# A change to a kernel

A Trainium2 kernel in Tile. Each change is traced through the code before it is run; then its result is given, and at the end why.

## The inputs

From the reference program:

~~~python
D_MODEL = 1024
BATCH = 1
SEQ = 1024
DEPTH = 1
HEAD_DIM = 64
NSA_HEADS = 8
NSA_KV = 2
NSA_REP = NSA_HEADS // NSA_KV
RWKV_HEADS = 8
NSA_WIDTH = NSA_HEADS * HEAD_DIM
RWKV_WIDTH = RWKV_HEADS * HEAD_DIM
MIX_WIDTH = NSA_WIDTH + RWKV_WIDTH
KV_WIDTH = NSA_KV * HEAD_DIM
ROPE_DIM = HEAD_DIM // 4
ROPE_THETA = 500000.0
CMP_BLOCK = 32
CMP_STRIDE = 16
CMP_HIDDEN = 256
SEL_BLOCK = 64
SEL_TOPK = 8
WINDOW = 512
Q_BLOCK = 128
DECAY_RANK = 64
ICLR_RANK = 64
RWKV_SHIFT_WIDTH = 3 * RWKV_WIDTH + DECAY_RANK + ICLR_RANK
IN_SIZES = (NSA_WIDTH, KV_WIDTH, KV_WIDTH, KV_WIDTH, KV_WIDTH, KV_WIDTH, KV_WIDTH,
            3 * NSA_HEADS, NSA_WIDTH, RWKV_SHIFT_WIDTH, RWKV_WIDTH)
IN_WIDTH = sum(IN_SIZES)
SCALE = HEAD_DIM ** -0.5
RMS_EPS = 1e-6
GN_EPS = 64e-5
NEG_INF = -1e30
FORCE_BONUS = 1e3
kernel_name = "hymba_nsa_rwkv7_hybrid"
_drawn_inputs = setup_inputs
def setup_inputs(seed: int = 0) -> dict:
    key = jax.random.key(seed)
    ks = jax.random.split(key, 24)
    f32 = jnp.float32
    def nrm(k, shape, scale):
        return jax.random.normal(k, shape, f32) * scale
    L = DEPTH
    return {
        "x": nrm(ks[0], (BATCH, SEQ, D_MODEL), 1.0),
        "norm_g": 1.0 + nrm(ks[1], (L, D_MODEL), 0.05),
        "w_in": nrm(ks[2], (L, D_MODEL, IN_WIDTH), D_MODEL ** -0.5),
        "cmp_pos_k": nrm(ks[3], (L, CMP_BLOCK, HEAD_DIM), 0.1),
        "cmp_w1_k": nrm(ks[4], (L, CMP_BLOCK * HEAD_DIM, CMP_HIDDEN), (CMP_BLOCK * HEAD_DIM) ** -0.5),
        "cmp_w2_k": nrm(ks[5], (L, CMP_HIDDEN, HEAD_DIM), CMP_HIDDEN ** -0.5),
        "cmp_pos_v": nrm(ks[6], (L, CMP_BLOCK, HEAD_DIM), 0.1),
        "cmp_w1_v": nrm(ks[7], (L, CMP_BLOCK * HEAD_DIM, CMP_HIDDEN), (CMP_BLOCK * HEAD_DIM) ** -0.5),
        "cmp_w2_v": nrm(ks[8], (L, CMP_HIDDEN, HEAD_DIM), CMP_HIDDEN ** -0.5),
        "shift_mu": jax.random.uniform(ks[9], (L, RWKV_SHIFT_WIDTH), f32),
        "decay_w0": jax.random.uniform(ks[10], (L, RWKV_WIDTH), f32, -4.0, 1.0),
        "decay_up": nrm(ks[11], (L, DECAY_RANK, RWKV_WIDTH), 0.1 * DECAY_RANK ** -0.5),
        "iclr_a0": nrm(ks[12], (L, RWKV_WIDTH), 0.5),
        "iclr_up": nrm(ks[13], (L, ICLR_RANK, RWKV_WIDTH), 0.5 * ICLR_RANK ** -0.5),
        "k_k": 0.85 + nrm(ks[14], (L, RWKV_WIDTH), 0.05),
        "k_a": 1.0 + nrm(ks[15], (L, RWKV_WIDTH), 0.05),
        "r_k": nrm(ks[16], (L, RWKV_WIDTH), 0.1),
        "gn_w": 1.0 + nrm(ks[17], (L, RWKV_WIDTH), 0.05),
        "gn_b": nrm(ks[18], (L, RWKV_WIDTH), 0.02),
        "w_out": nrm(ks[19], (L, MIX_WIDTH, D_MODEL), MIX_WIDTH ** -0.5),
        "final_g": 1.0 + nrm(ks[20], (D_MODEL,), 0.05),
    }
def setup_inputs(seed=0):
    import zlib
    import numpy as np
    out = dict(_drawn_inputs(seed))
    spreads = {}
    factors = {'cmp_pos_k': 8.0,
     'cmp_w1_k': 3.713,
     'cmp_w2_k': 3.753,
     'cmp_pos_v': 6.011,
     'decay_up': 8.0,
     'k_k': 6.378,
     'k_a': 2.952,
     'gn_w': 3.099,
     'gn_b': 7.681}
    for name, (base, spread) in spreads.items():
        noise = np.random.default_rng([zlib.crc32(name.encode()), seed]).standard_normal(out[name].shape)
        drawn = base * np.exp(spread * noise) if base else spread * noise
        out[name] = __import__('jax').numpy.asarray(drawn.astype(out[name].dtype))
    for name, factor in factors.items():
        out[name] = (out[name] * factor).astype(out[name].dtype)
    return out
~~~

## The kernel

This version passes the check below. Parts that the changes do not touch are left out, as marked.

~~~python
import math
from contextlib import ExitStack
import numpy as np
import concourse.bass as bass
import concourse.tile as tile
from concourse import mybir
from concourse.masks import make_identity
FT = mybir.dt.float32
FR = mybir.dt.float32r
BF = mybir.dt.bfloat16
I32 = mybir.dt.int32
AF = mybir.ActivationFunctionType
OP = mybir.AluOpType
AX = mybir.AxisListType
PSUM = bass.MemoryType.PSUM
DRAM = bass.MemoryType.DRAM
S = 1024
D = 1024
NEG = -1e30
C_Q, C_KC, C_VC, C_KS, C_VS, C_KW, C_VW, C_GL, C_GN, C_R = (
    0, 512, 640, 768, 896, 1024, 1152, 1280, 1304, 1816)
C_K, C_V, C_WD, C_GR = 2328, 2840, 3352, 3480
DECAY = math.exp(-0.5)
def shape_constants():
# ... lines 25 to 27 left out
    half = 8
# ... lines 29 to 34 left out
    pair = np.tile(pair, (2, 1)).astype(f32)
    tri = np.where(p[None, :] > p[:, None], f32(NEG), f32(0))
    edge = np.where(p[None, :] <= p[:, None], f32(NEG), f32(0))
# ... lines 38 to 61 left out
M_PAIR, M_ONES, M_CEN, M_LANE, M_END = 0, 128, 256, 384, 640
L_CM, L_IMP, L_END = 512, 1024, 1097
def trunk_kernel(ctx, tc, x, norm_g, w_in, cmp_pos_k, cmp_w1_k, cmp_w2_k, cmp_pos_v, cmp_w1_v,
# ... lines 65 to 67 left out
    V, A, G, T = nc.vector, nc.scalar, nc.gpsimd, nc.tensor
    def plain(a):
        return a.bitcast(FT) if a.dtype == FR else a
    def dma(o, i):
        return nc.sync.dma_start(plain(o), plain(i))
    def show(name, ap):
        if dbg and name in dbg:
            dma(dbg[name], ap)
    def pool(stack, name, side=None, space=None, bufs=1):
        kw = dict(name=name, bufs=bufs, reuse_waits="tile")
        if side:
            kw["side"] = side
        if space:
            kw["space"] = space
        return stack.enter_context(tc.tile_pool(**kw))
    const = ctx.enter_context(tc.tile_pool(name="const", bufs=1, side="left"))
    small = ctx.enter_context(tc.tile_pool(name="small", bufs=2, side="left"))
    dram = ctx.enter_context(tc.tile_pool(name="dram", bufs=1, space=DRAM))
# ... lines 86 to 88 left out
    def psJ(name="pj"):
        return jps.tile([128, 512], FT, tag="J", name=name, bufs=2)
    def st(dt=FT, name="st"):
        return pj.tile([128, 512], dt, tag="st", name=name, bufs=3)
    def mm(o, l, r, start=True, stop=True):
        return T.matmul(o, l, r, start=start, stop=stop)
    ident = const.tile([128, 128], FT, name="ident")
    make_identity(nc, ident)
    mi = pj.tile([128, M_LANE - M_ONES], FT, name="mi")
    ones2 = mi[:, 0:128]
    center = mi[:, 128:256]
    pair01 = pj.tile([128, 128], BF, name="pair01")
    rst = pj.tile([128, 512], BF, name="rst")
    G.memset(rst, 1.0)
    G.memset(rst.rearrange("p (c t) -> p c t", t=64)[:, :, 0:1], 0.0)
    cols = const.tile([128, 80], FT, name="cols")
    NP = 73
# ... lines 106 to 119 left out
    dv = const.tile([128, 13 + 4 * 4], FT, name="dv")
    def prepare_constants(prow):
        p = psJ("pcol")
        T.transpose(p[:, :NP], prow[:NP, :], ident[:NP, :NP])
        V.tensor_copy(cols[:, :NP], p[:, :NP])
        V.tensor_scalar(dv[:, 0:13], cols[:, 0:13], -1.0, 1.0, op0=OP.mult, op1=OP.add)
        V.tensor_scalar(dv[:, 13:21], cols[:, 13:21], 0.5, None, op0=OP.mult)
        V.tensor_scalar(dv[:, 21:25], cols[:, 25:29], -0.5, 1.0, op0=OP.mult, op1=OP.add)
        V.tensor_scalar(dv[:, 25:29], cols[:, 25:29], 0.5, None, op0=OP.mult)
    def mu(i):
        return cols[:, i:i + 1]
    def omm(i):
        return dv[:, i:i + 1]
    def hw0(f):
        return dv[:, 13 + f:14 + f]
    def ha0(f):
        return dv[:, 17 + f:18 + f]
    def kkc(f):
        return cols[:, 21 + f:22 + f]
    def ka1(f):
        return dv[:, 21 + f:22 + f]
    def ka2(f):
        return dv[:, 25 + f:26 + f]
    def rkc(f):
        return cols[:, 29 + f:30 + f]
    def gnw(f):
        return cols[:, 33 + f:34 + f]
    def gnb(f):
        return cols[:, 37 + f:38 + f]
    def rsqrt(pool, v, n, tag, wide=None):
        ii = pool.tile([128, n], I32, tag=tag + "i", name=tag + "i")
        y = pool.tile([128, n], FT, tag=tag + "y", name=tag + "y")
        a = pool.tile([128, n], FT, tag=tag + "a", name=tag + "a")
        V.tensor_scalar(ii, v.bitcast(I32), 1, None, op0=OP.arith_shift_right)
        if n == 1:
            hv = pool.tile([128, 1], FT, tag=tag + "h", name=tag + "h")
# ... lines 156 to 170 left out
    dQ = dram.tile([512, S], FT, name="dQ")
    dU = dram.tile([128, 3, 512], FR, name="dU")
    dQH = dram.tile([512, S], FR, name="dQH")
    dQL = dram.tile([512, S], FR, name="dQL")
    dKH = [dram.tile([128, S], FR, name=f"dKH{b}") for b in range(2)]
    dKL = [dram.tile([128, S], FR, name=f"dKL{b}") for b in range(2)]
    dKC = [dram.tile([128, S], FT, name=f"dKC{b}") for b in range(2)]
    dKF = [dram.tile([128, S], FT, name=f"dKF{b}") for b in range(2)]
    dV = dram.tile([2, S, 128], FT, name="dV")
    dSG = dram.tile([4, 128, S], FT, name="dSG")
    dS = [dram.tile([128, 512], FT, name=f"dS{n}") for n in range(8)]
    dY = dram.tile([4, 128, S], FT, name="dY")
    dSR = dram.tile([4, 128, S], FT, name="dSR")
    hh = [pj.tile([128, 8, 512], FR, name=f"hh{i}") for i in range(2)]
    hl = [pj.tile([128, 8, 512], FR, name=f"hl{i}") for i in range(2)]
    wv = w_in.rearrange("l (k p) c -> p (l k) c", p=128)
    gt = const.tile([128, 8, 24], FT, name="gt")
    def start_stage():
        sp = pool(start_stack, "start", "right")
        sps = pool(start_stack, "startps", "right", PSUM)
        gb = sp.tile([128, D], FT, name="gb")
        xr = x.rearrange("b (n p) d -> (b n) p d", p=128)
        xts = [sp.tile([128, D], FT, name=f"x{t}") for t in range(8)]
# ... lines 194 to 198 left out
        for q in range(4):
            dma(xts[q + 1], xr[q + 1])
            raw = sp.tile([128, 2, 280], FT, name=f"vr{q}")
# ... lines 202 to 206 left out
        prow = sp.tile([80, 128], FT, name="prow")
        ups = [sp.tile([128, 512], FT, name=f"up{i}") for i in range(2)]
        pair = sp.tile([128, 128], FT, name="pair")
        load_constants(prow, ups, pair)
        for raw in raws:
            h_ = sp.tile([128, 2, 280], FR, tag="vh", name="vh", bufs=4)
            l_ = sp.tile([128, 2, 280], FR, tag="vl", name="vl", bufs=4)
# ... lines 214 to 218 left out
        for t in range(8):
            xt = xts[t]
            h = sp.tile([128, D], FT, tag="h", name="h", bufs=3)
            ss = small.tile([128, 2], FT, tag="ss", name="ss", bufs=3)
            vv = small.tile([128, 1], FT, tag="vv", name="vv", bufs=3)
# ... lines 224 to 233 left out
            p = sps.tile([128, 1024], FT, tag="ht", name="ht", bufs=2)
# ... lines 235 to 255 left out
        V.tensor_scalar(gt, gt, 0.5, 0.5, op0=OP.mult, op1=OP.add)
        up = sp.tile([128, 3, 512], FR, name="up")
# ... lines 258 to 262 left out
    def load_w(pieces, name, q):
        ks = slice(4 * q, 4 * q + 4)
        raw = pj.tile([128, 4, 128], FT, tag="wr", name=name + "r", bufs=1)
        for src, n, dst in pieces:
            dma(raw[:, :, dst:dst + n], wv[:, ks, src:src + n])
        wh = pj.tile([128, 4, 128], FR, tag="wh", name=name + "h", bufs=3)
        wl = pj.tile([128, 4, 128], FR, tag="wl", name=name + "l", bufs=3)
        A.activation(wh, raw, AF.Copy)
        V.tensor_tensor(wl, raw, wh.bitcast(FT), op=OP.subtract)
        return wh, wl
    class Group:
        def __init__(self, name, pieces, use):
            self.name, self.pieces, self.use, self.w = name, pieces, use, []
        def load(self, n):
            while len(self.w) < n:
                self.w.append(load_w(self.pieces, self.name, len(self.w)))
        def run(self):
            for half in range(2):
                p = psJ("p_" + self.name)
                for k in range(8):
                    wh, wl = (t[:, k % 4, :] for t in self.w[k // 4])
                    a, b = hh[half][:, k, :], hl[half][:, k, :]
                    mm(p, wh, a, start=(k == 0), stop=False)
                    yield
                    mm(p, wl, a, start=False, stop=False)
                    yield
                    mm(p, wh, b, start=False, stop=(k == 7))
                    if k == 7:
                        self.use(p, half)
                    yield
    class Filler:
        def __init__(self, groups):
            self.groups, self.at, self.gen = groups, -1, None
        def step(self, n):
# ... lines 297 to 310 left out
        def through(self, name):
            last = [g.name for g in self.groups].index(name)
            while self.at < last or (self.at == last and self.gen is not None):
                self.step(1)
    def shifted(i, outs):
        last = []
        def use(p, half):
            mt = pj.tile([128, 513], FT, tag="mt", name="mt", bufs=1)
            if half == 0:
                G.memset(mt[:, 0:1], 0.0)
            else:
                G.tensor_copy(mt[:, 0:1], last[0])
            A.activation(mt[:, 1:513], p, AF.Copy, scale=mu(i))
            if half == 0:
                last.append(small.tile([128, 1], FT, tag="last", name="last"))
                G.tensor_copy(last[0], mt[:, 512:513])
            V.scalar_tensor_tensor(outs[half], p, omm(i), mt[:, 0:512], op0=OP.mult, op1=OP.add)
        return use
    wS = pj.tile([128, S], FR, name="wS")
    aS = pj.tile([128, S], FR, name="aS")
    up_f = {}
    state = [None]
    HP = [slice(0, 64), slice(64, 128)]
    OP_ = [slice(64, 128), slice(0, 64)]
    def r2(name, bufs, shape=(128, 512), dt=FT):
        return rw.tile(list(shape), dt, tag=name, name=name, bufs=bufs)
    def e2(name, bufs, shape=(128, 512)):
        return re.tile(list(shape), FT, tag=name, name=name, bufs=bufs)
    def s2t():
        return e2("s2", 5)
    def psb1(tag, bufs=1):
        return lambda name: rps.tile([128, 512], FT, tag=tag, name=name, bufs=bufs)
    psE, psB, psN, psC, psY = psb1("E"), psb1("B", 2), psb1("N"), psb1("C"), psb1("Y")
    def v3(t, n=64):
        return t.rearrange("p (c t) -> p c t", t=n)
    def wkv_elementwise(n):
# ... lines 347 to 350 left out
        if hf == 0:
            up_f[f] = rw.tile([128, 3, 128], FR, tag="up", name="up", bufs=2)
# ... lines 353 to 358 left out
        A.activation(cum, p, AF.Tanh, bias=hw0(f), scale=0.5)
        G.tensor_scalar(cum, cum, -0.5 * DECAY, -0.5 * DECAY, op0=OP.mult, op1=OP.add)
        V.tensor_tensor_scan(cum, rst, cum, 0.0, op0=OP.mult, op1=OP.add)
        P = s2t()
        A.activation(P, cum, AF.Exp)
        iP = s2t()
        A.activation(iP, cum, AF.Exp, scale=-1.0)
# ... lines 366 to 370 left out
        A.activation(th, p, AF.Tanh, bias=ha0(f), scale=0.5)
        sq = s2t()
        A.activation(sq, k, AF.Square, scale=kkc(f))
# ... lines 374 to 377 left out
        ss = small.tile([128, 8], FT, tag="kss", name="kss")
# ... lines 379 to 386 left out
        V.scalar_tensor_tensor(kkn, k, kkc(f), pn, op0=OP.mult, op1=OP.mult)
# ... lines 388 to 393 left out
        V.scalar_tensor_tensor(kkn, th, 1.0, kkn, op0=OP.add, op1=OP.mult)
        V.scalar_tensor_tensor(bk[:, :, 0, :], kk3, 0.5, iP3, op0=OP.mult, op1=OP.mult)
        V.tensor_scalar(th, th, ka2(f), ka1(f), op0=OP.mult, op1=OP.add)
        G.tensor_tensor(th, th, k, op=OP.mult)
# ... lines 398 to 401 left out
        V.scalar_tensor_tensor(rk, r, rkc(f), th, op0=OP.mult, op1=OP.mult)
# ... lines 403 to 406 left out
        V.tensor_tensor(sv, p, v, op=OP.mult)
        dma(dS[n], sv)
        PC = small.tile([128, 8], FT, tag="PC", name="PC", bufs=4)
# ... lines 410 to 412 left out
    def wkv_products(n):
# ... lines 414 to 417 left out
        dA = dram.tile([2, 2, 8, 32, 32], FT, tag="dA", name="dA", bufs=2)
        dT = dram.tile([2, 2, 8, 32, 32], FT, tag="dT", name="dT", bufs=2)
# ... lines 420 to 506 left out
    def wkv_chain(n):
# ... lines 508 to 514 left out
        py = psY("py")
        for c in range(8):
            pc = psC("pc")
            o = slice(c * 64, c * 64 + 64)
            z = small.tile([128, 64], FT, tag="z", name="z", bufs=1)
            s0 = small.tile([128, 64], FT, tag="s0", name="s0")
# ... lines 521 to 539 left out
            elif u["hf"] == 0:
                st_ = small.tile([128, 64], FT, tag="st", name="st", bufs=1)
# ... lines 542 to 552 left out
    def wkv_norm(n):
# ... lines 554 to 558 left out
        vv = small.tile([128, 8], FT, tag="yss", name="yss")
# ... lines 560 to 568 left out
        V.tensor_tensor(y, y, pn, op=OP.mult)
        V.scalar_tensor_tensor(y, y, gnb(f), sv, op0=OP.add, op1=OP.add)
        dma(dY[f, :, hf * 512:hf * 512 + 512], y)
        yield
    def silu2(dst):
        def use(p, half):
            o = st(name="silu")
            A.activation(o, p, AF.Tanh, scale=0.5)
            V.scalar_tensor_tensor(o, o, 1.0, p, op0=OP.add, op1=OP.mult)
            dma(dst[:, half * 512:half * 512 + 512], o)
        return use
    def split_out(scale, dfull, dh, dl, rows0):
        def use(p, half):
            hs = slice(half * 512, half * 512 + 512)
            a, ah, al = st(FT, "spa"), st(FR, "sph"), st(FR, "spl")
            A.activation(a, p, AF.Copy, scale=scale)
            A.activation(ah, a, AF.Copy)
            V.tensor_tensor(al, a, ah.bitcast(FT), op=OP.subtract)
            dma(dfull[rows0:rows0 + 128, hs], a)
            for e in range(2):
                r = slice(e * 64 + 16, e * 64 + 64)
                o = slice(rows0 + e * 64 + 16, rows0 + e * 64 + 64)
                dma(dh[o, hs], ah[r, :])
                dma(dl[o, hs], al[r, :])
# ... lines 593 to 617 left out
    def compress(b, w1, w2):
# ... lines 619 to 625 left out
        w2t = cp.tile([128, 2, 64], FT, tag="w2", name="w2", bufs=1)
        dma(w2t, w2.rearrange("l (n p) d -> p (l n) d", p=128))
        s2 = cp.tile([128, 2, 126], FT, tag="cs2", name="cs2", bufs=1)
# ... lines 629 to 644 left out
        A.activation(s2, p2, AF.Tanh, scale=0.5)
        V.scalar_tensor_tensor(s2, s2, 1.0, p2, op0=OP.add, op1=OP.mult)
# ... lines 647 to 665 left out
    K1, K2, vt = {}, {}, []
    def load_keys(b):
        ag = aq.tile([104, 8, 128], FR, tag="q2", name="ag", bufs=3).bitcast(FT).rearrange(
            "p h t -> p (h t)")
        for g in range(2):
            gs = slice(g * 64, g * 64 + 64)
            k1 = ka.tile([128, S], FR, name=f"k1{b}{g}")
            for e in range(2):
                dma(k1[e * 64:e * 64 + 64, :], dKH[b][gs, :])
            K1[b, g] = k1
        dma(ag[64:104, :], aug[b])
        for g in range(2):
            gs = slice(g * 64, g * 64 + 64)
            k2 = ka.tile([104, S], FR, name=f"k2{b}{g}")
            dma(k2[0:64, :], dKL[b][gs, :])
            A.activation(k2[64:104, :], ag[64:104, :], AF.Copy)
            K2[b, g] = k2
        t = ka.tile([128, 8, 128], FT, name=f"vt{b}")
        dma(t, dV[b].rearrange("(n p) c -> p n c", p=128))
        vt.append(t)
    def load_queries(i, n):
        L = {"n": n}
        qs = slice(i * 128, i * 128 + 128)
        hv = dQH.rearrange("(h d) t -> d h t", d=64)[:, :, qs]
        lv = dQL.rearrange("(h d) t -> d h t", d=64)[:, :, qs]
        L["qt"] = h2("qt", 2, (128, 4, 128))
        dma(L["qt"], dQ.rearrange("(r p) t -> p r t", p=128)[:, :, qs])
        L["q1"] = aq.tile([128, 8, 128], FR, tag="q1", name="q1", bufs=2)
        dma(L["q1"][0:64], hv)
        dma(L["q1"][64:128], lv)
        for b in range(2):
            L["q2", b] = aq.tile([104, 8, 128], FR, tag="q2", name="q2", bufs=3)
            dma(L["q2", b][0:64], hv)
        return L
    def compressed(i, L):
        p = psM("pcs")
        mm(p, identb, cmb[:, i:i + 1, :].to_broadcast([128, 8, 64]), stop=False)
        for j in range(4):
            mm(p[:, j * 128:(j + 1) * 128], L["qt"][:, j, :],
               kcD[:, j // 2].rearrange("p e c -> p (e c)"), start=False, stop=(j == 3))
        m8 = sm.tile([128, 8], FT, tag="m8", name="m8")
        s8 = p.rearrange("p (h c) -> p h c", c=64)
        V.tensor_reduce(m8, s8, axis=AX.X, op=OP.max)
        pe = h2("pe", 1, (128, 8, 64))
        V.tensor_tensor(pe, s8, m8.unsqueeze(2).to_broadcast([128, 8, 64]), op=OP.subtract)
        A.activation(pe, pe, AF.Exp)
        z8 = sm.tile([128, 8], FT, tag="z8", name="z8")
        V.tensor_reduce(z8, pe, axis=AX.X, op=OP.add)
        V.reciprocal(z8, z8)
        if i == 0:
            V.tensor_scalar(z8, z8, row31, None, op0=OP.mult)
        gv = gt[:, i, :].rearrange("p (h b) -> p h b", b=3)[:, :, 0]
        pw = h2("pw", 1, (128, 4, 2, 64))
        if i >= 4:
            V.tensor_tensor(pe, pe, z8.unsqueeze(2).to_broadcast([128, 8, 64]), op=OP.mult)
            sp = sm.tile([128, 2, 68], FT, tag="sp", name="sp")
            V.memset(sp[:, :, 0:4], 0.0)
# ... lines 723 to 726 left out
            im = sm.tile([128, 2, 16], FT, tag="im", name="im")
            hf_ = sm.tile([128, 2, 16], FT, tag="imh", name="imh")
# ... lines 729 to 734 left out
            for g in range(2):
                t8 = sm.tile([128, 8], FT, tag="t8", name="t8")
                V.max(t8, im[:, g, :])
                sl = sm.tile([128, 16], FT, tag="sl", name="sl")
# ... lines 739 to 742 left out
        else:
            pg = sm.tile([128, 8], FT, tag="pg", name="pg")
            V.tensor_tensor(pg, gv, z8, op=OP.mult)
        V.tensor_tensor(pw.rearrange("p r g c -> p g r c"), pe.rearrange("p (g r) c -> p g r c", g=2),
                        pg.rearrange("p (g r) -> p g r", g=2).unsqueeze(3)
                        .to_broadcast([128, 2, 4, 64]), op=OP.mult)
        p = psM("pct")
        for r in range(4):
            T.transpose(p[:, r * 128:(r + 1) * 128], pw[:, r].rearrange("p g c -> p (g c)"), ident)
        pct = h2("pct", 1)
        A.activation(pct, p, AF.Copy)
        p = psM("poc")
        for g in range(2):
            gs = slice(g * 64, g * 64 + 64)
            mm(p[gs, :], vc[gs, :], pct[gs, :])
        L["oc"] = h2("oc", 2)
        A.activation(L["oc"], p, AF.Copy)
        show(f"oc{i}", L["oc"])
    def span(i, b):
        return 0 if b == 0 else max(0, i - 4)
    def row_max(i, b, L):
        k0 = span(i, b)
        nk = i + 1 - k0
        edge = b == 1 and i >= 4
        lo = k0 + 1 if edge else k0
        q1 = L["q1"]
        bm = sm.tile([128, 8, 16], FT, tag="bm", name="bm")
        for g in range(2):
            for kt, mask in ((i, TRI),) + (((k0, EDGE),) if edge else ()):
                p = psS("pd")
                mm(p, identb, maskb[:, mask:mask + 1, :].to_broadcast([128, 4, 128]), stop=False)
                for r in range(4):
                    mm(p[:, r * 128:(r + 1) * 128], q1[:, g * 4 + r, :],
                       K1[b, g][:, kt * 128:(kt + 1) * 128], start=False, stop=(r == 3))
                j = 2 * (kt - k0)
                V.tensor_reduce(bm[:, g * 4:g * 4 + 4, j:j + 2],
                                p.rearrange("p (r b c) -> p r b c", b=2, c=64), axis=AX.X, op=OP.max)
        for c0 in range(lo, i, 4):
            w = min(4, i - c0)
            n = 4 // w
            for h0 in range(0, 8, n):
                p = psS("ps")
                for h in range(h0, h0 + n):
                    mm(p[:, (h - h0) * w * 128:(h - h0 + 1) * w * 128], q1[:, h, :],
                       K1[b, h // 4][:, c0 * 128:(c0 + w) * 128])
                j = 2 * (c0 - k0)
                V.tensor_reduce(bm[:, h0:h0 + n, j:j + 2 * w],
                                p[:, :n * w * 128].rearrange("p (h b c) -> p h b c", h=n, c=64),
                                axis=AX.X, op=OP.max)
        nm = nmt[b][L["n"] % 2]
        if b == 0 and i < 4:
            G.memset(nm[:, 64:96], 0.0)
        if b == 0 and i >= 4:
            for g in range(2):
                v = bm[:, g * 4:g * 4 + 4, :2 * nk]
                V.tensor_tensor(v, v, nm[:, 64 + 16 * g:64 + 16 * g + 2 * nk].unsqueeze(1)
                                .to_broadcast([128, 4, 2 * nk]), op=OP.add)
        V.tensor_reduce(nm[:, 96:104], bm[:, :, :2 * nk], axis=AX.X, op=OP.max, negate=True)
        p = psM("pnm")
        T.transpose(p[:104, :128], nm, ident)
        V.tensor_tensor(L["q2", b][64:104], p[64:104, None, :128].to_broadcast([40, 8, 128]),
                        rowsel[64:104, :].unsqueeze(2).to_broadcast([40, 8, 128]), op=OP.mult)
    def branch(i, b, L):
        k0 = span(i, b)
        nk = i + 1 - k0
        po = psO("po")
        acc, first = [None, None], [None, None]
        for kt in range(nk):
            w = slice((k0 + kt) * 128, (k0 + kt + 1) * 128)
            mask = TRI_T if kt == nk - 1 else EDGE_T if b == 1 and i >= 4 and kt == 0 else None
            pr = []
            for g in range(2):
                gh = slice(g * 4, g * 4 + 4)
                p = psT("pst")
                mm(p, K1[b, g][:, w], L["q1"][:, gh, :], stop=False)
                mm(p, K2[b, g][:, w], L["q2", b][:, gh, :], start=False, stop=mask is None)
                if mask is not None:
                    mm(p, identb, maskb[:, mask:mask + 1, :].to_broadcast([128, 4, 128]), start=False)
                t = h2("prob", 5)
                A.activation(t, p, AF.Exp)
                pr.append(t)
            for g in range(2):
                mm(po[g * 64:g * 64 + 64, :], vt[b][:, k0 + kt, g * 64:g * 64 + 64], pr[g],
                   start=(kt == 0), stop=(kt == nk - 1))
            for g in range(2):
                if kt == 0:
                    acc[g] = pr[g]
                elif kt == 1:
                    s = a2("acc", 2)
                    G.tensor_tensor(s, acc[g], pr[g], op=OP.add)
                    acc[g] = s
                else:
                    G.tensor_tensor(acc[g], acc[g], pr[g], op=OP.add)
        zz = sm.tile([128, 2, 4], FT, tag="zz", name="zz")
        for g in range(2):
            p = psM("pz")
            for r in range(4):
                T.transpose(p[:, r * 128:(r + 1) * 128], acc[g][:, r * 128:(r + 1) * 128], ident)
            V.tensor_reduce(zz[:, g, :], p.rearrange("p (r k) -> p r k", r=4), axis=AX.X, op=OP.add)
        rr = sm.tile([128, 4, 2], FT, tag="rr", name="rr")
        V.reciprocal(zz, zz)
        V.tensor_tensor(rr.rearrange("p r g -> p g r"), zz,
                        gt[:, i, :].rearrange("p (g r b) -> p g r b", g=2, r=4)[:, :, :, 1 + b],
                        op=OP.mult)
        wide = a2("wide", 1, (128, 8, 64))
        G.tensor_tensor(wide, rr.rearrange("p r g -> p (r g)").unsqueeze(2).to_broadcast([128, 8, 64]),
                        ones64.unsqueeze(1).to_broadcast([128, 8, 64]), op=OP.mult)
        p = psM("prt")
        for r in range(4):
            T.transpose(p[:, r * 128:(r + 1) * 128],
                        wide[:, 2 * r:2 * r + 2, :].rearrange("p a b -> p (a b)"), ident)
        rt = a2("rt", 1)
        A.activation(rt, p, AF.Copy)
        if b == 0:
            L["t"] = a2("t1", 1)
            V.tensor_tensor(L["t"], po, rt, op=OP.mult)
            G.tensor_tensor(L["t"], L["t"], L["oc"], op=OP.add)
        else:
            t = L["t"]
            sg = a2("sg", 2)
            dma(sg.rearrange("p (r t) -> p r t", r=4),
                dSG.rearrange("r p t -> p r t")[:, :, i * 128:i * 128 + 128])
            V.tensor_tensor(rt, po, rt, op=OP.mult)
            V.tensor_tensor(t, t, rt, op=OP.add)
            show(f"on{i}", t)
            V.scalar_tensor_tensor(t, t, 0.5, sg, op0=OP.mult, op1=OP.mult)
            split_mix(i, 0, t.rearrange("p (r t) -> p r t", r=4))
    wo_h, wo_l = [], []
    def load_w_out():
        wn = w_out.rearrange("l (n x) c -> (l n) x c", x=512)
        for k in range(8):
            raw = f4([128, D], FT, "wor")
            if k < 4:
                for g in range(2):
                    r0 = g * 256 + k * 64
                    dma(raw[g * 64:g * 64 + 64, :], wn[0, r0:r0 + 64, :])
            else:
                dma(raw, wn[1, (k - 4) * 128:(k - 3) * 128, :])
            h_, l_ = w4([128, D], FR, "woh"), w4([128, D], FR, "wol")
            A.activation(h_, raw, AF.Copy)
            G.tensor_tensor(l_, raw, h_.bitcast(FT), op=OP.subtract)
            wo_h.append(h_)
            wo_l.append(l_)
    xr = x.rearrange("b (n p) d -> (b n) p d", p=128)
    orr = out.rearrange("b (n p) d -> (b n) p d", p=128)
    mix = {}
    def split_mix(i, k0, src):
        mh, ml = mix[i]
        A.activation(mh[:, k0:k0 + 4, :], src, AF.Copy)
        V.tensor_tensor(ml[:, k0:k0 + 4, :], src, mh[:, k0:k0 + 4, :].bitcast(FT), op=OP.subtract)
    def mix_rwkv(i):
        qs = slice(i * 128, i * 128 + 128)
        mix[i] = [at.tile([128, 8, 128], FR, tag=n, name=n, bufs=2) for n in ("mh", "ml")]
        yr, sr = a2("yr", 1, (128, 4, 128)), a2("sg", 2, (128, 4, 128))
        dma(yr, dY.rearrange("f p t -> p f t")[:, :, qs])
        dma(sr, dSR.rearrange("f p t -> p f t")[:, :, qs])
        G.tensor_tensor(yr, yr, sr, op=OP.mult)
        A.activation(yr, yr, AF.Copy, scale=0.5)
        split_mix(i, 4, yr)
    def output(i):
        mh, ml = mix[i]
        xt = f4([128, D], FT, "xt")
        dma(xt, xr[i])
        ss = sm.tile([128, 2], FT, tag="oss", name="oss")
        for half in range(2):
            hs = slice(half * 512, half * 512 + 512)
            p = psT("pout")
            for n, k in enumerate((4, 5, 6, 7, 0, 1, 2, 3)):
                mm(p, mh[:, k, :], wo_h[k][:, hs], start=(n == 0), stop=False)
                mm(p, ml[:, k, :], wo_h[k][:, hs], start=False, stop=False)
                mm(p, mh[:, k, :], wo_l[k][:, hs], start=False, stop=(n == 7))
            V.tensor_tensor(xt[:, hs], p, xt[:, hs], op=OP.add)
            A.activation(a2("sg", 2), xt[:, hs], AF.Square, accum_out=ss[:, half:half + 1])
            if half == 0:
                yield
        G.tensor_tensor(xt[:, hs], xt[:, hs], fg[:, hs], op=OP.mult)
        vv = sm.tile([128, 1], FT, tag="ovv", name="ovv")
        V.tensor_scalar(ss[:, 0:1], ss[:, 0:1], 1.0 / D, 1e-6, op0=OP.mult, op1=OP.add)
        V.scalar_tensor_tensor(vv, ss[:, 1:2], 1.0 / D, ss[:, 0:1], op0=OP.mult, op1=OP.add)
        rs = rsqrt(sm, vv, 1, "ors")
        V.scalar_tensor_tensor(xt[:, 0:512], xt[:, 0:512], rs, fg[:, 0:512], op0=OP.mult,
                               op1=OP.mult)
        A.activation(xt[:, hs], xt[:, hs], AF.Copy, scale=rs)
        for half in range(2):
            hs = slice(half * 512, half * 512 + 512)
            dma(orr[i][:, hs], xt[:, hs])
        yield
# ... lines 930 to 935 left out
    def g_rkv(f, i):
        outs = []
        def use(p, half):
            if not outs:
                outs.append(shifted(i * 4 + f, mixed[f, i]))
            outs[0](p, half)
        mixed[f, i] = [None, None]
        def start(p, half):
            mixed[f, i][half] = e2("mix" + "rkv"[i], 3)
            use(p, half)
        return Group("rkv"[i] + str(f), [((C_R, C_K, C_V)[i] + f * 128, 128, 0)], start)
# ... lines 947 to 949 left out
        def use(p, half):
            t = ts[half] = st()
            sh(p, half)
            hs = slice(half * 512, half * 512 + 512)
            lo = st(FR)
            A.activation(t[0:64], t[0:64], AF.Tanh)
            for r, o, d in ((HP[0], HP[1], wS), (HP[1], HP[0], aS)):
                A.activation(d[r, hs], t[r], AF.Copy)
                V.tensor_tensor(lo[r], t[r], d[r, hs].bitcast(FT), op=OP.subtract)
                dma(d[o, hs], lo[r])
        return Group("wda", [(C_WD, 128, 0)], use)
    def g_gr(f):
        return Group(f"gr{f}", [(C_GR + f * 128, 128, 0)], silu2(dSR[f]))
    def g_kc(b):
        def use(p, half):
            a = st(name="kca")
            A.activation(a, p, AF.Copy)
            dma(dKC[b][:, half * 512:half * 512 + 512], a)
        return Group(f"kc{b}", [((C_KC, C_VC)[b], 128, 0)], use)
    def g_k(b):
        return Group(("ks", "kw")[b], [((C_KS, C_KW)[b], 128, 0)], split_out(1.0, dKF[b], dKH[b], dKL[b], 0))
    def g_q(r):
        return Group(f"q{r}", [(C_Q + r * 128, 128, 0)], split_out(0.125, dQ, dQH, dQL, r * 128))
    def g_gn(r):
        return Group(f"gn{r}", [(C_GN + r * 64, 64, 0), (C_GN + 256 + r * 64, 64, 64)], silu2(dSG[r]))
# ... lines 975 to 981 left out
    U = {}
    def piece(gen):
        with tc.high_priority(offset=100000):
            return next(gen, None)
    def whole(gen):
        with tc.high_priority(offset=100000):
            for _ in gen:
                pass
# ... lines 990 to 1001 left out
        for gen in (chain,) + tuple(s[2] for s in sides):
            whole(gen)
    TRI, EDGE, TRI_T, EDGE_T = range(4)
    maskb = const.tile([128, 4, 128], BF, name="maskb")
    cmb = const.tile([128, 8, 64], BF, name="cmb")
    kcD = const.tile([128, 2, 2, 64], FT, name="kcD")
    vc = const.tile([128, 64], FT, name="vc")
    cmp_stack = ExitStack()
    def c4(shape, dt, name):
        return cp.tile(shape, dt, tag="c4", name=name, bufs=7)
# ... lines 1012 to 1025 left out
    def queries_stage():
        filler.through("q3")
        rotate(8, [dQ], [dQH], [dQL])
        yield
# ... lines 1030 to 1058 left out
    sm = pool(ctx, "sm", "right", bufs=2)
    ps = pool(ctx, "ps2", "right", PSUM)
    def psb(tag, bufs):
        return lambda name: ps.tile([128, 512], FT, tag=tag, name=name, bufs=bufs)
    psT, psS, psM = psb("T", 2), psb("S", 2), psb("M", 2)
    nmt = [[ka.tile([128, 104], FT, name=f"nm{b}{j}") for j in range(2)] for b in range(2)]
    for b in range(2):
        for j in range(2):
            G.memset(nmt[b][j][:, 0:96], 0.0)
    identb = ka.tile([128, 128], BF, name="identb")
    V.tensor_copy(identb, ident)
    ones64 = ka.tile([128, 64], FT, name="ones64")
    G.memset(ones64, 1.0)
    keep = ka.tile([128, L_END - L_IMP], FT, name="keep")
    impb, row31, rowsel = keep[:, 0:64], keep[:, 64:65], keep[:, 65:73]
    aq_stack = ExitStack()
    aq = pool(aq_stack, "aq", "right")
    def h2(name, bufs, shape=(128, 512)):
        return aq.tile(list(shape), FT, tag=name, name=name, bufs=bufs)
    TILES = (1, 5, 4, 3, 6, 2, 7, 0)
    L = load_queries(TILES[0], 0)
    dma(keep, late[:, L_IMP:])
    load_keys(0)
    compressed(TILES[0], L)
    load_keys(1)
    row_max(TILES[0], 0, L)
    row_max(TILES[0], 1, L)
    filler.through("gr3")
    proj_stack.close()
    at = pool(ctx, "at", "left")
    pso = pool(ctx, "pso", "left", PSUM)
    def psO(name):
        return pso.tile([128, 512], FT, tag="O", name=name, bufs=2)
    def a2(name, bufs, shape=(128, 512)):
        return at.tile(list(shape), FT, tag=name, name=name, bufs=bufs)
    def f4(shape, dt, name):
        return at.tile(shape, dt, tag="f4", name=name, bufs=2)
    def w4(shape, dt, name):
        return at.tile(shape, dt, tag="w4", name=name, bufs=16)
    fg = a2("fg", 1, (128, D))
    dma(fg, final_g.unsqueeze(0).to_broadcast([128, D]))
    outs = [output(i) for i in TILES]
    for n, i in enumerate(TILES):
        if n:
            row_max(i, 1, L)
        if n > 1:
            next(outs[n - 2])
        if n < 7:
            j = TILES[n + 1]
            L1 = load_queries(j, n + 1)
            compressed(j, L1)
        branch(i, 0, L)
        if n < 7:
            row_max(j, 0, L1)
        mix_rwkv(i)
        branch(i, 1, L)
        if n > 1:
            next(outs[n - 2])
        if n == 0:
            load_w_out()
        L = L1
    for o in outs:
        for _ in o:
            pass
    aq_stack.close()
_INS = ['x', 'norm_g', 'w_in', 'cmp_pos_k', 'cmp_w1_k', 'cmp_w2_k', 'cmp_pos_v', 'cmp_w1_v',
        'cmp_w2_v', 'shift_mu', 'decay_w0', 'decay_up', 'iclr_a0', 'iclr_up', 'k_k', 'k_a', 'r_k',
        'gn_w', 'gn_b', 'w_out', 'final_g']
_CONST = ['rope', 'misc', 'late', 'aug']
_OUTS = [((1, 1024, 1024), 'float32')]
def kernel(**inputs):
# ... lines 1130 to 1134 left out
    for name in _INS + _CONST:
        a = np.ascontiguousarray(given[name])
        arrays[f"in_{name}_dram"] = a
        args.append(nc.dram_tensor(f"in_{name}_dram", a.shape, mybir.dt.from_np(a.dtype),
                                   kind="ExternalInput").ap())
    for i, (shape, dtype) in enumerate(_OUTS):
        dt = mybir.dt.from_np(np.dtype(dtype))
        args.append(nc.dram_tensor(f"out_{i}_dram", shape, dt, kind="ExternalOutput").ap())
# ... lines 1143 to 1148 left out
~~~

## The check

Each version is built for the chip and then run in the instruction-level simulator with its race detector on. The run must end, and the outputs must be finite and agree with the reference within bounds. A version can fail by a data race, a semaphore race, a deadlock, NaN or inf, wrong values, a read of memory that it has not written, or a refusal by the build. The simulator fills memory that was never written with NaN and refuses most reads of bytes that still belong to an earlier tile. Tile gives a tile its slot at its first write; tiles of one tag take their slots in the order in which the code first writes them, while other ready work may be reordered; a deadlock over slots is found when the kernel is built.

## Change 1, to the kernel above

~~~diff
--- before.py
+++ after.py
@@ -703,6 +703,7 @@
         for j in range(4):
             mm(p[:, j * 128:(j + 1) * 128], L["qt"][:, j, :],
                kcD[:, j // 2].rearrange("p e c -> p (e c)"), start=False, stop=(j == 3))
+        yield
         m8 = sm.tile([128, 8], FT, tag="m8", name="m8")
         s8 = p.rearrange("p (h c) -> p h c", c=64)
         V.tensor_reduce(m8, s8, axis=AX.X, op=OP.max)
@@ -749,6 +750,7 @@
         p = psM("pct")
         for r in range(4):
             T.transpose(p[:, r * 128:(r + 1) * 128], pw[:, r].rearrange("p g c -> p (g c)"), ident)
+        yield
         pct = h2("pct", 1)
         A.activation(pct, p, AF.Copy)
         p = psM("poc")
@@ -758,6 +760,7 @@
         L["oc"] = h2("oc", 2)
         A.activation(L["oc"], p, AF.Copy)
         show(f"oc{i}", L["oc"])
+        yield
     def span(i, b):
         return 0 if b == 0 else max(0, i - 4)
     def row_max(i, b, L):
@@ -777,6 +780,7 @@
                 j = 2 * (kt - k0)
                 V.tensor_reduce(bm[:, g * 4:g * 4 + 4, j:j + 2],
                                 p.rearrange("p (r b c) -> p r b c", b=2, c=64), axis=AX.X, op=OP.max)
+                yield
         for c0 in range(lo, i, 4):
             w = min(4, i - c0)
             n = 4 // w
@@ -789,6 +793,7 @@
                 V.tensor_reduce(bm[:, h0:h0 + n, j:j + 2 * w],
                                 p[:, :n * w * 128].rearrange("p (h b c) -> p h b c", h=n, c=64),
                                 axis=AX.X, op=OP.max)
+                yield
         nm = nmt[b][L["n"] % 2]
         if b == 0 and i < 4:
             G.memset(nm[:, 64:96], 0.0)
@@ -802,15 +807,25 @@
         T.transpose(p[:104, :128], nm, ident)
         V.tensor_tensor(L["q2", b][64:104], p[64:104, None, :128].to_broadcast([40, 8, 128]),
                         rowsel[64:104, :].unsqueeze(2).to_broadcast([40, 8, 128]), op=OP.mult)
-    def branch(i, b, L):
+        yield
+    def row_max_pieces(i, b):
         k0 = span(i, b)
-        nk = i + 1 - k0
-        po = psO("po")
-        acc, first = [None, None], [None, None]
-        for kt in range(nk):
-            w = slice((k0 + kt) * 128, (k0 + kt + 1) * 128)
-            mask = TRI_T if kt == nk - 1 else EDGE_T if b == 1 and i >= 4 and kt == 0 else None
-            pr = []
+        edge = b == 1 and i >= 4
+        n = 4 if edge else 2
+        for c0 in range(k0 + 1 if edge else k0, i, 4):
+            n += 8 // (4 // min(4, i - c0))
+        return n + 1
+    class Branch:
+        def __init__(self, i, b, L):
+            self.i, self.b, self.L = i, b, L
+            self.k0 = span(i, b)
+            self.nk = i + 1 - self.k0
+            self.pr, self.acc, self.po = {}, None, None
+        def scores(self, kt):
+            i, b, L = self.i, self.b, self.L
+            w = slice((self.k0 + kt) * 128, (self.k0 + kt + 1) * 128)
+            mask = TRI_T if kt == self.nk - 1 else EDGE_T if b == 1 and i >= 4 and kt == 0 else None
+            pr = self.pr[kt] = h2("prob", 3, (128, 1024))
             for g in range(2):
                 gh = slice(g * 4, g * 4 + 4)
                 p = psT("pst")
@@ -818,55 +833,60 @@
                 mm(p, K2[b, g][:, w], L["q2", b][:, gh, :], start=False, stop=mask is None)
                 if mask is not None:
                     mm(p, identb, maskb[:, mask:mask + 1, :].to_broadcast([128, 4, 128]), start=False)
-                t = h2("prob", 5)
-                A.activation(t, p, AF.Exp)
-                pr.append(t)
+                A.activation(pr[:, g * 512:(g + 1) * 512], p, AF.Exp)
+        def values(self, kt):
+            if kt == 0:
+                self.po = psO("po")
+            pr = self.pr.pop(kt)
             for g in range(2):
-                mm(po[g * 64:g * 64 + 64, :], vt[b][:, k0 + kt, g * 64:g * 64 + 64], pr[g],
-                   start=(kt == 0), stop=(kt == nk - 1))
+                mm(self.po[g * 64:g * 64 + 64, :], vt[self.b][:, self.k0 + kt, g * 64:g * 64 + 64],
+                   pr[:, g * 512:(g + 1) * 512], start=(kt == 0), stop=(kt == self.nk - 1))
+            if kt == 0:
+                self.acc = pr
+            else:
+                s = a2("acc", 1, (128, 1024)) if kt == 1 else self.acc
+                G.tensor_tensor(s, self.acc, pr, op=OP.add)
+                self.acc = s
+            if kt == self.nk - 1:
+                self.ps = a2("pos", 1)
+                A.activation(self.ps, self.po, AF.Copy)
+        def finish(self):
+            i, b, L = self.i, self.b, self.L
+            zz = sm.tile([128, 2, 4], FT, tag="zz", name="zz")
             for g in range(2):
-                if kt == 0:
-                    acc[g] = pr[g]
-                elif kt == 1:
-                    s = a2("acc", 2)
-                    G.tensor_tensor(s, acc[g], pr[g], op=OP.add)
-                    acc[g] = s
-                else:
-                    G.tensor_tensor(acc[g], acc[g], pr[g], op=OP.add)
-        zz = sm.tile([128, 2, 4], FT, tag="zz", name="zz")
-        for g in range(2):
-            p = psM("pz")
+                p = psM("pz")
+                for r in range(4):
+                    T.transpose(p[:, r * 128:(r + 1) * 128],
+                                self.acc[:, g * 512 + r * 128:g * 512 + (r + 1) * 128], ident)
+                V.tensor_reduce(zz[:, g, :], p.rearrange("p (r k) -> p r k", r=4), axis=AX.X, op=OP.add)
+                yield
+            rr = sm.tile([128, 4, 2], FT, tag="rr", name="rr")
+            V.reciprocal(zz, zz)
+            V.tensor_tensor(rr.rearrange("p r g -> p g r"), zz,
+                            gt[:, i, :].rearrange("p (g r b) -> p g r b", g=2, r=4)[:, :, :, 1 + b],
+                            op=OP.mult)
+            wide = a2("wide", 1, (128, 8, 64))
+            G.tensor_tensor(wide, rr.rearrange("p r g -> p (r g)").unsqueeze(2).to_broadcast([128, 8, 64]),
+                            ones64.unsqueeze(1).to_broadcast([128, 8, 64]), op=OP.mult)
+            p = psM("prt")
             for r in range(4):
-                T.transpose(p[:, r * 128:(r + 1) * 128], acc[g][:, r * 128:(r + 1) * 128], ident)
-            V.tensor_reduce(zz[:, g, :], p.rearrange("p (r k) -> p r k", r=4), axis=AX.X, op=OP.add)
-        rr = sm.tile([128, 4, 2], FT, tag="rr", name="rr")
-        V.reciprocal(zz, zz)
-        V.tensor_tensor(rr.rearrange("p r g -> p g r"), zz,
-                        gt[:, i, :].rearrange("p (g r b) -> p g r b", g=2, r=4)[:, :, :, 1 + b],
-                        op=OP.mult)
-        wide = a2("wide", 1, (128, 8, 64))
-        G.tensor_tensor(wide, rr.rearrange("p r g -> p (r g)").unsqueeze(2).to_broadcast([128, 8, 64]),
-                        ones64.unsqueeze(1).to_broadcast([128, 8, 64]), op=OP.mult)
-        p = psM("prt")
-        for r in range(4):
-            T.transpose(p[:, r * 128:(r + 1) * 128],
-                        wide[:, 2 * r:2 * r + 2, :].rearrange("p a b -> p (a b)"), ident)
-        rt = a2("rt", 1)
-        A.activation(rt, p, AF.Copy)
-        if b == 0:
-            L["t"] = a2("t1", 1)
-            V.tensor_tensor(L["t"], po, rt, op=OP.mult)
-            G.tensor_tensor(L["t"], L["t"], L["oc"], op=OP.add)
-        else:
-            t = L["t"]
-            sg = a2("sg", 2)
-            dma(sg.rearrange("p (r t) -> p r t", r=4),
-                dSG.rearrange("r p t -> p r t")[:, :, i * 128:i * 128 + 128])
-            V.tensor_tensor(rt, po, rt, op=OP.mult)
-            V.tensor_tensor(t, t, rt, op=OP.add)
-            show(f"on{i}", t)
-            V.scalar_tensor_tensor(t, t, 0.5, sg, op0=OP.mult, op1=OP.mult)
-            split_mix(i, 0, t.rearrange("p (r t) -> p r t", r=4))
+                T.transpose(p[:, r * 128:(r + 1) * 128],
+                            wide[:, 2 * r:2 * r + 2, :].rearrange("p a b -> p (a b)"), ident)
+            if b == 0:
+                L["t"] = a2("t1", 1)
+                V.tensor_tensor(L["t"], p, self.ps, op=OP.mult)
+                G.tensor_tensor(L["t"], L["t"], L["oc"], op=OP.add)
+            else:
+                t = L["t"]
+                sg = a2("sg", 2)
+                dma(sg.rearrange("p (r t) -> p r t", r=4),
+                    dSG.rearrange("r p t -> p r t")[:, :, i * 128:i * 128 + 128])
+                V.tensor_tensor(self.ps, p, self.ps, op=OP.mult)
+                V.tensor_tensor(t, t, self.ps, op=OP.add)
+                show(f"on{i}", t)
+                V.scalar_tensor_tensor(t, t, 0.5, sg, op0=OP.mult, op1=OP.mult)
+                split_mix(i, 0, t.rearrange("p (r t) -> p r t", r=4))
+            yield
     wo_h, wo_l = [], []
     def load_w_out():
         wn = w_out.rearrange("l (n x) c -> (l n) x c", x=512)
@@ -899,18 +919,20 @@
         G.tensor_tensor(yr, yr, sr, op=OP.mult)
         A.activation(yr, yr, AF.Copy, scale=0.5)
         split_mix(i, 4, yr)
-    def output(i):
+    def output(i, tags=(0, 0)):
         mh, ml = mix[i]
         xt = f4([128, D], FT, "xt")
         dma(xt, xr[i])
         ss = sm.tile([128, 2], FT, tag="oss", name="oss")
         for half in range(2):
             hs = slice(half * 512, half * 512 + 512)
-            p = psT("pout")
+            p = (psP, psM)[tags[half]]("pout")
             for n, k in enumerate((4, 5, 6, 7, 0, 1, 2, 3)):
                 mm(p, mh[:, k, :], wo_h[k][:, hs], start=(n == 0), stop=False)
                 mm(p, ml[:, k, :], wo_h[k][:, hs], start=False, stop=False)
                 mm(p, mh[:, k, :], wo_l[k][:, hs], start=False, stop=(n == 7))
+                if n < 7:
+                    yield
             V.tensor_tensor(xt[:, hs], p, xt[:, hs], op=OP.add)
             A.activation(a2("sg", 2), xt[:, hs], AF.Square, accum_out=ss[:, half:half + 1])
             if half == 0:
@@ -1061,6 +1083,7 @@
     def psb(tag, bufs):
         return lambda name: ps.tile([128, 512], FT, tag=tag, name=name, bufs=bufs)
     psT, psS, psM = psb("T", 2), psb("S", 2), psb("M", 2)
+    PEQ = {mybir.EngineType.PE}
     nmt = [[ka.tile([128, 104], FT, name=f"nm{b}{j}") for j in range(2)] for b in range(2)]
     for b in range(2):
         for j in range(2):
@@ -1079,16 +1102,20 @@
     L = load_queries(TILES[0], 0)
     dma(keep, late[:, L_IMP:])
     load_keys(0)
-    compressed(TILES[0], L)
+    for _ in compressed(TILES[0], L):
+        pass
     load_keys(1)
-    row_max(TILES[0], 0, L)
-    row_max(TILES[0], 1, L)
+    for b in range(2):
+        for _ in row_max(TILES[0], b, L):
+            pass
     filler.through("gr3")
     proj_stack.close()
     at = pool(ctx, "at", "left")
     pso = pool(ctx, "pso", "left", PSUM)
     def psO(name):
-        return pso.tile([128, 512], FT, tag="O", name=name, bufs=2)
+        return pso.tile([128, 512], FT, tag="O", name=name, bufs=1)
+    def psP(name):
+        return pso.tile([128, 512], FT, tag="P", name=name, bufs=1)
     def a2(name, bufs, shape=(128, 512)):
         return at.tile(list(shape), FT, tag=name, name=name, bufs=bufs)
     def f4(shape, dt, name):
@@ -1097,29 +1124,63 @@
         return at.tile(shape, dt, tag="w4", name=name, bufs=16)
     fg = a2("fg", 1, (128, D))
     dma(fg, final_g.unsqueeze(0).to_broadcast([128, D]))
-    outs = [output(i) for i in TILES]
-    for n, i in enumerate(TILES):
-        if n:
-            row_max(i, 1, L)
-        if n > 1:
-            next(outs[n - 2])
-        if n < 7:
-            j = TILES[n + 1]
-            L1 = load_queries(j, n + 1)
-            compressed(j, L1)
-        branch(i, 0, L)
-        if n < 7:
-            row_max(j, 0, L1)
-        mix_rwkv(i)
-        branch(i, 1, L)
-        if n > 1:
-            next(outs[n - 2])
-        if n == 0:
-            load_w_out()
-        L = L1
-    for o in outs:
-        for _ in o:
-            pass
+    outs = [output(i, (0, n > 5)) for n, i in enumerate(TILES)]
+    class Side:
+        def __init__(self):
+            self.pieces = []
+        def add(self, gen, n, start=0.0, stop=1.0):
+            for k in range(n):
+                self.pieces.append((start + (stop - start) * (k + 0.5) / n, len(self.pieces), gen))
+        def emit(self, upto):
+            self.pieces.sort(key=lambda x: x[:2])
+            while self.pieces and self.pieces[0][0] <= upto:
+                next(self.pieces.pop(0)[2], None)
+    late_values = []
+    def run(br, side):
+        for kt in range(br.nk):
+            br.scores(kt)
+            late_values.append((br, kt))
+            side.emit((kt + 0.6) / br.nk)
+            if len(late_values) > 1:
+                u, k = late_values.pop(0)
+                u.values(k)
+            side.emit((kt + 1) / br.nk)
+    before = None
+    with tc.manual_schedule(engines=PEQ):
+        for n, i in enumerate(TILES):
+            L1 = None
+            if n < 7:
+                j = TILES[n + 1]
+                L1 = load_queries(j, n + 1)
+            for b in range(2):
+                side = Side()
+                br = Branch(i, b, L)
+                if before is not None:
+                    at_ = min(0.9, 1.3 / br.nk)
+                    side.add(before.finish(), 3, at_, 1.0)
+                if b == 0:
+                    if n:
+                        side.add(row_max(i, 1, L), row_max_pieces(i, 1), 0.0, 0.8)
+                    if n < 7:
+                        side.add(compressed(j, L1), 3, 0.0, 0.9)
+                elif n < 7:
+                    side.add(row_max(j, 0, L1), row_max_pieces(j, 0), 0.0, 0.8)
+                if n > 1:
+                    side.add(outs[n - 2], 8)
+                if b == 1:
+                    mix_rwkv(i)
+                run(br, side)
+                before = br
+                if n == 0 and b == 1:
+                    load_w_out()
+            L = L1
+        u, k = late_values.pop(0)
+        u.values(k)
+        fin = before.finish()
+        for m, o in enumerate(outs[6:]):
+            for k, _ in enumerate(o):
+                if m == 0 and k in (4, 6, 12):
+                    next(fin)
     aq_stack.close()
 _INS = ['x', 'norm_g', 'w_in', 'cmp_pos_k', 'cmp_w1_k', 'cmp_w2_k', 'cmp_pos_v', 'cmp_w1_v',
         'cmp_w2_v', 'shift_mu', 'decay_w0', 'decay_up', 'iclr_a0', 'iclr_up', 'k_k', 'k_a', 'r_k',
~~~

### Trace

1. Hunks in order.
 - `compressed` becomes a generator with three yields: after the `pcs` matmuls, after the `pct` transposes, at the end.
 - `row_max` yields after each `V.tensor_reduce` into `bm` and once at the end; `row_max_pieces` counts those yields.
 - `branch` becomes class `Branch`: `scores`, `values`, `finish`. Tag `prob` goes from 5 x [128,512] to 3 x [128,1024]; `acc` from 2 x 512 to 1 x 1024; `rt` is dropped and `pos` (1 x 512) added.
 - `output` takes `tags`, uses `psP` or `psM` in place of `psT`, and yields after each of the first seven k steps per half.
 - `PEQ` is defined; the first `compressed` and `row_max` calls are drained.
 - PSUM tag `O` goes from 2 bufs to 1; new tag `P` has 1.
 - The main loop is rewritten with `Side`, `run`, `late_values`, under `tc.manual_schedule(engines=PEQ)`, so TensorE order is code order.

2. Space. `aq`: `prob` was 5*2048 = 10240 bytes per partition, now 3*4096 = 12288, +2048. `at`: `acc` 4096 before and after, `rt` -2048, `pos` +2048, net 0. The total of `aq` with its neighbours cannot be formed, and growth is 2 KiB. PSUM: T, S, M two each make 6 banks, O 1 and P 1 make 8, as before with O 2.

3. Piece counts. `row_max` for i=5, b=0: k0=0, edge false, diagonal loop 2 yields; c0=0: w=4, n=1, 8 yields; c0=4: w=1, n=4, 2 yields; final 1: 13. `row_max_pieces`: 2 + 8//1 + 8//4 + 1 = 13. For w=3, n=4//3=1, so 8 on both sides. For i=5, b=1: k0=1, edge, 4 diagonal yields, lo=2, w=3, 8 yields, 1: 13 against 4+8+1. For i=0: 2+1=3. Equal.

4. `output` yields: half 0 has 7 plus 1, half 1 has 7, and the last: 16. Two sides of 8 pieces each (b=0 and b=1) consume exactly 16. `finish` yields 2 inside its g loop and 1 at the end: 3 pieces. `compressed`: 3. Every generator is fully emitted up to its last yield because `side.emit((kt + 1) / br.nk)` ends at 1.0 and the largest position is below 1.

5. When are the outputs first entered? `outs = [output(i, ...) ...]` only builds generators, so `mix[i]` is read at the first `next`. `outs[n-2]` is first run in tile n, b=0. Tile n-2's `split_mix(i, 0, ...)` is in `finish` of its b=1 branch, emitted in tile n-1, b=0. Thus `mix` is fully written before. `mix` tag `mh` has 2 bufs: `mix_rwkv(i)` at tile n, b=1 allocates a third tile while `outs[n-2]` still reads the first.

6. Is that a slot deadlock? `mix_rwkv` for n=2 is traced before the second eight pieces of `outs[0]`. Its write of `mh` is on ScalarE: `A.activation(mh[:, k0:k0 + 4, :], src, AF.Copy)`. It needs the slot of `mix[TILES[0]]`, whose last readers are half 1 matmuls of `outs[0]`, coming later in program text. In the old loop, the second `next(outs[n - 2])` also came after `mix_rwkv(i)`, with half 1 after it, and ScalarE is not in manual order, so the allocation waits and other ready work proceeds. What waits on the new mh? `yr` (bufs 1), `sg` (bufs 2) and the ScalarE `split_mix`. `sg` matters: outs half 1 does `A.activation(a2("sg", 2), ...)`, which in tag order comes after `sr` of `mix_rwkv`. `sr` is written by DMA, needing no mh slot, and is freed by the G multiply into `yr`; `yr` previous is freed by the earlier split. So `sg` frees. PE does not need new mh until tile n+2. No cycle.

7. PE manual order against slots. `run` for tile n, b: `scores(kt)`, side pieces, `values` of the previous kt. Each `scores` takes two T tiles, freed by Exp into `prob`. `prob` slots: 3. Scores(kt) is written while kt-1 is unconsumed; `acc` at kt=0 is `self.acc = pr`, which keeps the slot until the kt=1 add, or until `finish` if nk=1. Live at scores(kt): kt-1, maybe kt-2; with kt=0 as acc: scores(2) follows scores(1), scores(0) with values(0) done and values(1) not: slots 0, 1, 2 held. scores(3) comes after values(2-1)=values(1), which frees slot 0 by the G add. Fits.

8. The nk=1 case: TILES[7]=0, both branches have nk=1. Branch (0,0): scores(0) at the start, late (2,1)'s last value then pops. Prob(0,0) slot is held until `before.finish()` in branch (0,1)'s side. In (0,1): scores(0) takes another slot; holding: (0,0), (0,1) and none other, since (2,1) kt=2 was added by G at its values. Then side pieces up to 0.6 run, with finish at at_=min(0.9, 1.3)=0.9, so positions 0.917, 0.95, 0.983, emitted after values(0) of (0,0). Order: scores(0,1), emit(0.6), values((0,0),0), emit(1): finish (0,0). Correct: acc is set. Fits.

9. Does `finish` for longer branches come after the previous branch's last `values`? That values runs in kt=0 of the next `run`, between emit(0.6/nk) and emit(1/nk). Start of finish: at_=1.3/nk, first piece above it, for nk=2: 0.65+; emit at kt=1 (0.8). After. For nk=1, 0.9 > 0.6. Fine; `self.ps` and `self.acc` exist.

10. `acc` bufs 1: branch B's `acc` tile is first written at values(1) of B, which comes in kt=2 of B or in the next run if nk=2. The previous finish reads the old acc in PE transposes `pz`, at positions at_+(1-at_)/6 and halfway. Case nk=9 does not occur; take nk=7 (i=6, b=0): at_=0.186, piece one at 0.321, piece two at 0.593. values(1) is emitted in kt=2, before emit(3/7=0.43) and after emit(2.6/7=0.371). Piece two (second `pz`, g=1) sits at 0.593: kt=3 end (0.571) no, kt=4 (0.657) yes. So the new acc's write, on GpSimd, waits for a PE transpose three kt later. What does PE do in between? values(2), scores(3), scores(4), then finish piece two.

11. Can PE get there? acc(B) cannot be written until old acc is released. prob slots: kt=0 held (acc add pending), kt=1 held (same add reads it). scores(2) took the third slot. scores(3) needs a slot: 0, 1, 2 all held: 0 and 1 by the blocked add, 2 by values(2) and its add. scores(3) Exp has no slot. The two T tiles of scores(3) can be filled by PE without the Exp. Then PE order: after scores(3), emit(3.6/7=0.514): pieces below; then values(2), which reads prob 2, done; emit(0.571); then scores(4): needs T slots held by unexecuted Exps of scores(3): blocked in PE order. Finish piece two comes after scores(4). A cycle: scores(4) waits T, T waits Exp(3), Exp(3) waits prob, prob waits G add(1), add(1) waits acc slot, acc slot waits `pz` g=1, which PE order puts behind scores(4).

12. Does old acc come from an `a2("acc")` tile in that case? TILES[4]=6, n=4. For b=0, before is tile TILES[3]=3, b=1, i=3: k0=0, nk=4, so acc was allocated at kt=1. Yes. The position: at_=min(0.9,1.3/7)=0.1857; width 0.8143; pieces at 0.1857+0.8143*(0.5/3)=0.3214, 0.5929, 0.8643. `finish` piece one runs up to the first yield: p(g=0), reduce. Piece two: g=1. The old acc needs both. Confirmed.

13. Earlier occurrence: n=1, i=5, b=0: nk=6, before is (1,1) with nk=2, whose acc exists (kt=1). at_=0.2167, pieces at 0.347, 0.608, 0.869. Emits: kt=2: 0.433, 0.5; kt=3: 0.6, 0.667. Piece two at 0.608 comes after emit(0.6), so after values(2) of kt=3, in emit(0.667): before scores(4). Needs: scores(3) T tiles filled with no Exp (two T slots, free after Exp(2)); values(2) reads prob 2, available, written before. Then piece two runs. `psM` for pz: other M users meanwhile are row_max's `pnm` and compressed, freed by VectorE or ScalarE. Is ScalarE free? It is not manual, so Exp(3) waits on allocation while other work goes. So n=1 b=0 passes narrowly; i=5, b=1: nk=5 (k0=1), at_=0.26, pieces 0.383, 0.63, 0.877; emits kt=2: 0.52, 0.6; kt=3: 0.72. Fine. i=4 has nk=5 in both; i=3 has 4.

14. So only nk=7 and 8 strain: i=6 b=0 nk=7 and i=7 b=0 nk=8. For nk=8: at_=0.1625, piece two at 0.581, emits kt=3: 0.45, 0.5; kt=4: 0.575, then 0.625; again after scores(4). Both are stuck as in step 11, n=4 first. Rechecking the two-T count: each `scores` takes both T slots, so scores(4) g=0 needs Exp(3) g=0 done. Exp(3) writes prob tile 4th, needing prob 0 released. Prob 0 is read by values(0) matmuls and add(1) `G.tensor_tensor(s, self.acc, pr)`, whose output s is the blocked tile. The third prob slot rotation offers nothing else: prob 2's add follows add(1) by `self.acc`.

15. Whether slots might come from elsewhere: `h2("prob", 3, ...)` fixes three, `a2("acc", 1, ...)` one, `psb("T", 2)` two. Whether `manual_schedule` keeps PE strictly in code order is read from its name and `PEQ`; if PE could be reordered, `pz` g=1 would be ready and go first. The name supports the strict reading.

16. Weighing: operands look legal (`L["t"]` product takes one PSUM input, p; `self.ps` is SBUF), values are algebraically the same, and counts match. The slot cycle at tile n=4, b=0 between `acc`, `prob`, T and TensorE order is fixed on every schedule that keeps PE order. Forecast: a deadlock found at build.

Verdict before the run: it deadlocks (chance of passing: 13 in 100).

### Result

The version deadlocked.

~~~text
DeadlockException: Deadlock detected!
Tile q2_8468 (needed by I-8469, InstDMACopy from kernel.py::72) is waiting for a slot of tag 'q2' (without tag= or offset=, a tile's tag is its name) of pool 'aq' (bufs=3); all of that tag's slots are held by q2_8053, q2_8055, q2_8466.
Tile q1_8897 (needed by I-8898, InstDMACopy from kernel.py::72) is waiting for a slot of tag 'q1' (without tag= or offset=, a tile's tag is its name) of pool 'aq' (bufs=2); all of that tag's slots are held by q1_8050, q1_8463.
Tile yr_9091 (needed by I-9093, InstDMACopy from kernel.py::72) is waiting for a slot of tag 'yr' (without tag= or offset=, a tile's tag is its name) of pool 'at' (bufs=1); all of that tag's slots are held by yr_8709.
Tile acc_8568 (needed by I-8569, InstTensorTensor from kernel.py::848) is waiting for a slot of tag 'acc' (without tag= or offset=, a tile's tag is its name) of pool 'at' (bufs=1); all of that tag's slots are held by acc_8379.
Tile xt_9310 (needed by I-9311, InstDMACopy from kernel.py::72) is waiting for a slot of tag 'f4' of pool 'at' (bufs=2); all of that tag's slots are held by xt_8487, xt_8921.
Tile prob_8573 (needed by I-8577, InstActivation from kernel.py::836) is waiting for a slot of tag 'prob' (without tag= or offset=, a tile's tag is its name) of pool 'aq' (bufs=3); all of that tag's slots are held by prob_8470, prob_8506, prob_8544.
Tile pst_8615 (needed by I-8616, InstMatmult from kernel.py::94) is waiting for a slot of tag 'T' of pool 'ps2' (bufs=2); all of that tag's slots are held by pst_8574, pst_8578.
If the tiles on a line above must be live at the same time, raise bufs= for their tag or give some of them another tag.
  line 1204, in kernel: with tile.TileContext(nc, schedule_with_timeline_sim=True) as tc:
~~~

## Trying a fix

Step 11 found this. acc_8568 waits on acc_8379; prob_8573 has its three slots held; pst_8615 waits on pst_8574 and pst_8578. The q2, q1, yr and xt lines follow. `side.add(before.finish(), 3, at_, 1.0)` must place both `pz` pieces before `scores(4)`; that needs no space.

~~~diff
--- before.py
+++ after.py
@@ -1158,5 +1158,5 @@
                 if before is not None:
                     at_ = min(0.9, 1.3 / br.nk)
-                    side.add(before.finish(), 3, at_, 1.0)
+                    side.add(before.finish(), 3, at_, min(1.0, 4 / br.nk))
                 if b == 0:
                     if n:
~~~

For nk of 4 or more, the finish pieces now sit at 1.75, 2.65 and 3.55 key tiles. The second `pz` is emitted before `scores(3)`, so the old `acc` is released. Shorter branches keep their positions, and the first piece still follows the previous branch's last `values`. Tags `M`, `wide` and `sg` keep a workable order, and no space is added. The remaining risk is a fault beyond tile n=4 or an unseen space total; passing is likelier than not. Chance of passing: 73 in 100.

The patched version passed the check.

The build now ends and the outputs agree in the simulator; the patched version was not run on a chip. The patch cures the fault and adds no space. It no longer spreads `finish` to the end of branches with `nk` above 4, 5 and 6 included, which the trace found safe. "must place both `pz` pieces" is too strong: a second `acc` slot, given space for its 4096 bytes per partition, should also free the add.

## Why change 1 failed

The rule is that under `manual_schedule(engines=PEQ)` TensorE keeps code order, so a wait at its head also holds the later reads that would end that wait. The failing and the passing build both fit this reading. Before the change TensorE was not under that schedule, and `branch` traced its own `pz` transposes at its end, ahead of every score of the next branch, so no code order held the old `acc` behind them.

On a chip. The build stops while the instructions are being ordered, so no program exists and nothing reaches a chip.

The trace in hindsight. Steps 10 to 12 and 14 decided it. Step 7's "frees slot 0 by the G add. Fits." is false at `nk` = 7 and 8, where that add waits for `acc`; step 11 put it right. Step 8's "(2,1)'s last value" and "(2,1) kt=2" are false: the tile before 0 is `TILES[6]` = 7, so the pair is (7,1), whose last is kt=4. Step 10's "three kt later" is false: the add is traced in trip 2 and the second `pz` in trip 4, two later. Step 10's list also puts `values(2)` ahead of `scores(3)`, while `run` traces `scores(3)` first; step 11 has the right order. Step 15 rested on the name `manual_schedule` for strict TensorE order; the failing build fits that reading, and so does the patched version, which passed with the pieces only moved.

To carry over. When a change fixes one engine's order, find for each new tile the last reader on that engine of the tile that holds its slot, and check that this reader stands in that order before any instruction whose own slots wait on the new tile, at every trip count.
